# A change to a kernel

A Trainium2 kernel in Tile for eight cores. Each change is traced through the code before it is run; then its result is given, and at the end why.

## The inputs

From the reference program:

~~~python
D_MODEL = 1024
BATCH = 1
SEQ = 2048
DEPTH = 1
GRID_W = 64
CTX_LEN = 256
N_FOURIER_GROUPS = 4
FOURIER_GROUP_DIM = 128
FOURIER_WIDTH = N_FOURIER_GROUPS * FOURIER_GROUP_DIM
NA_HEADS = 8
HEAD_DIM = 64
NA_WIDTH = NA_HEADS * HEAD_DIM
IN_WIDTH = FOURIER_WIDTH + 3 * NA_WIDTH
WIN_ROWS = 8
WIN_COLS = 16
N_BRANCHES = 2
D_FF = 4 * D_MODEL
ROPE_THETA = 10000.0
NORM_EPS = 1e-6
N_MOD = 6
kernel_name = "hybrid_fourier_natten_dit_block"
_drawn_inputs = setup_float32
def setup_float32(seed: int = 0) -> dict:
    key = jax.random.key(0)
    ks = jax.random.split(key, 20)
    nrm = lambda k, shape, s: jax.random.normal(k, shape, jnp.float32) * s
    return {
        "x": nrm(ks[0], (BATCH, SEQ, D_MODEL), 1.0),
        "c": nrm(ks[1], (BATCH, D_MODEL), 1.0),
        "ctx": nrm(ks[2], (BATCH, CTX_LEN, D_MODEL), 1.0),
        "c_ctx": nrm(ks[3], (D_MODEL,), 1.0),
        "w_ada": nrm(ks[4], (DEPTH, D_MODEL, N_MOD * D_MODEL), D_MODEL ** -0.5),
        "b_ada": nrm(ks[5], (DEPTH, N_MOD * D_MODEL), 0.02),
        "norm1_g": 1.0 + nrm(ks[6], (DEPTH, D_MODEL), 0.02),
        "norm2_g": 1.0 + nrm(ks[7], (DEPTH, D_MODEL), 0.02),
        "w_in": nrm(ks[8], (DEPTH, D_MODEL, IN_WIDTH), D_MODEL ** -0.5),
        "q_norm_g": 1.0 + nrm(ks[9], (DEPTH, HEAD_DIM), 0.02),
        "k_norm_g": 1.0 + nrm(ks[10], (DEPTH, HEAD_DIM), 0.02),
        "rpb": nrm(ks[11], (DEPTH, NA_HEADS, 2 * WIN_ROWS - 1, 2 * WIN_COLS - 1), 0.1),
        "w_branch_gate": nrm(ks[12], (DEPTH, D_MODEL, N_BRANCHES * D_MODEL), D_MODEL ** -0.5),
        "w_fourier_out": nrm(ks[13], (DEPTH, FOURIER_WIDTH, D_MODEL), FOURIER_WIDTH ** -0.5),
        "w_attn_out": nrm(ks[14], (DEPTH, NA_WIDTH, D_MODEL), NA_WIDTH ** -0.5),
        "w_out": nrm(ks[15], (DEPTH, D_MODEL, D_MODEL), D_MODEL ** -0.5),
        "w_mlp1": nrm(ks[16], (DEPTH, D_MODEL, D_FF), D_MODEL ** -0.5),
        "w_mlp2": nrm(ks[17], (DEPTH, D_FF, D_MODEL), D_FF ** -0.5),
    }
def setup_float32(seed=0):
    import zlib
    import numpy as np
    out = dict(_drawn_inputs(seed))
    spreads = {}
    factors = {'norm1_g': 8.0, 'norm2_g': 3.38, 'q_norm_g': 8.0, 'k_norm_g': 8.0, 'rpb': 8.0}
    for name, (base, spread) in spreads.items():
        noise = np.random.default_rng([zlib.crc32(name.encode()), seed]).standard_normal(out[name].shape)
        drawn = base * np.exp(spread * noise) if base else spread * noise
        out[name] = __import__('jax').numpy.asarray(drawn.astype(out[name].dtype))
    for name, factor in factors.items():
        out[name] = (out[name] * factor).astype(out[name].dtype)
    return out
def setup_inputs():
    return {k: jnp.asarray(v).astype(jnp.bfloat16) for k, v in setup_float32(0).items()}
~~~

## The kernel

This version passes the check below. Parts that the changes do not touch are left out, as marked.

~~~python
import numpy as np
import concourse.bass as bass
from concourse import mybir
BF = mybir.dt.bfloat16
F16 = mybir.dt.float16
F32 = mybir.dt.float32
ALU = mybir.AluOpType
# ... lines 8 to 13 stand in the diff
        "ctx": (None, eight, None),
        "rpb": (None, eight, None, None),
    }
def _tables():
    p = np.arange(128)
    ident = np.eye(128, dtype=np.float16)
    block = (p[:, None] // 16 == p[None, :] // 16).astype(np.float16)
    d = np.arange(128)[:, None]
    rt = np.concatenate(
# ... lines 23 to 33 left out
    inner = np.where(row_ok[:, :, None] & col_ok[:, None, :], 0.0, -30000.0).reshape(128, 576)
# ... lines 35 to 44 left out
    rope = np.zeros((8, 128, 4, 256), np.float16)
# ... lines 46 to 50 left out
    sel = np.zeros((4, 4, 2), np.float16)
    for m in range(4):
        sel[m, m] = 1.0
    flip = np.zeros((128, 128), np.float16)
    flip[p, a * 64 + 63 - c] = 1.0
    return consts, masks, cs_t, rope, sel.reshape(4, 8), flip
def kernel(tc, ins, outs):
    nc = tc.nc
    consts_np, masks_np, cs_np, rope_np, sel_np, flip_np = _tables()
    t_consts = nc.inline_tensor(consts_np, name="t_consts")
    t_masks = nc.inline_tensor(masks_np, name="t_masks")
    t_cs = nc.inline_tensor(cs_np, name="t_cs")
    t_rope = nc.inline_tensor(rope_np, name="t_rope")
    t_sel = nc.inline_tensor(sel_np, name="t_sel")
    t_flip = nc.inline_tensor(flip_np, name="t_flip")
    w_in = ins["w_in"][0].rearrange("(k p) n -> p k n", p=128)
    w_gate = ins["w_branch_gate"][0].rearrange("(k p) n -> p k n", p=128)
    w_fo = ins["w_fourier_out"][0].rearrange("(k p) n -> p k n", p=128)
    w_ao = ins["w_attn_out"][0].rearrange("(k p) n -> p k n", p=128)
    w_out = ins["w_out"][0].rearrange("(k p) n -> p k n", p=128)
    w_1 = ins["w_mlp1"][0].rearrange("(k p) n -> p k n", p=128)
    w_2 = ins["w_mlp2"][0].rearrange("(k p) n -> p k n", p=128)
    w_ada = ins["w_ada"][0].rearrange("(p k) n -> p k n", k=8)
    b_ada = ins["b_ada"]
    out = outs[0][0].rearrange("(t r p) n -> p r t n", r=8, t=2)
    with (
# ... lines 77 to 83 stand in the diff
            cnt[0] += 1
            return pool.tile(shape, dt, name=f"{name}_{cnt[0]}", offset=int(off * KB))
        def mm(shape, dt=F32):
            return pp.tile(shape, dt, name="mm", tag="mm", bufs=3)
        def big(shape, dt=F32):
            return pp.tile(shape, dt, name="big", tag="big", bufs=2)
        def aux(shape, dt=F32):
            return pp.tile(shape, dt, name="aux", tag="aux", bufs=1)
# ... lines 92 to 96 left out
        chain = []
        def load(dst, src, behind=None):
            d = nc.sync.dma_start(out=dst, in_=src)
            if behind is not None:
                after(d, behind, "the exchange goes first")
            elif len(chain) >= 2:
                after(d, chain[-2], "short DMA queue")
            chain.append(d)
            return d
        xt = S("xt", [128, 2, 1024], BF, 160)
        hxT = S("hxT", [128, 8, 288], F16, 164)
        qT = S("qT", [64, 8, 256], F16, 168.5)
        kT = S("kT", [64, 8, 288], F16, 172.5)
        vT = S("vT", [64, 8, 288], F16, 177)
        th = S("th", [128, 16, 256], F16, 181.5)
        cst = S("cst", [128, 512], F16, 189.5)
        ident, block, rtab, ones = (cst[:, 128 * i : 128 * i + 128] for i in range(4))
        msk = S("msk", [128, 640], F16, 190.5)
        colmask, inner = msk[:, 0:64], msk[:, 64:640]
# ... lines 116 to 123 left out
        gn = S("gn", [128, 16], F32, sm + 0.5625)
        gqk = S("gqk", [128, 16], F32, sm + 0.625)
        modA = S("modA", [128, 16], F32, sm + 0.6875)
        st = S("st", [128, 16], F32, sm + 0.75)
        sel = S("sel", [4, 8], F16, sm + 0.8125)
        bT = S("bT", [2, 128], BF, sm + 0.875)
        bT2 = S("bT2", [4, 128], BF, 61.25)
        cT = S("cT", [128, 2, 8], BF, sm + 1.125)
        cE = S("cE", [128, 2, 8], F32, sm + 1.1875)
        epsb = S("epsb", [128, 2], F32, sm + 1.25)
        nmx = S("nmx", [128, 16], F32, sm + 1.3125)
# ... lines 135 to 166 stand in the diff
            replica_groups=GROUPS,
            shared_outs=[ad1all[:], ad2all[:], kT[:], vT[:], qT[:], pall[:], yrecv[:]],
            sems=7,
        ) as cc:
            s_ad1, s_ad2, s_k, s_q, s_v, s_p, s_y = cc.sems
            nc.scalar.activation(out=cE[:], in_=cT[:], func=AF.Exp, scale=-1.0)
            nc.vector.tensor_scalar(out=cE[:], in0=cE[:], scalar1=1.0, scalar2=None, op0=ALU.add)
            nc.vector.reciprocal(out=cE[:], in_=cE[:])
            nc.vector.tensor_tensor(
                out=sT[:].rearrange("p k c -> p c k"), in0=cE[:], in1=cT[:], op=ALU.mult
            )
            pa = aux([128, 4])
            for m in range(2):
# ... lines 180 to 184 left out
                nc.tensor.matmul(o, lhsT=bT[:], rhs=sel[0:2, 2 * m : 2 * m + 2], start=False, stop=True)
            nc.vector.tensor_copy(ad1[:], pa[:])
            n = cc.remote_dma_broadcast_einops(
                ad1all[:].rearrange("p r m c -> p r (m c)"), ad1[:], remote_sem=s_ad1, repeat="R p f -> S p R f"
# ... lines 189 to 204 stand in the diff
                )
                nc.scalar.activation(out=st[0:pn, a:b], in_=st[0:pn, a:b], func=AF.Exp, scale=-0.5)
            for t in range(2):
                nc.vector.tensor_scalar(
# ... lines 209 to 232 stand in the diff
                nc.vector.scalar_tensor_tensor(
# ... lines 234 to 295 stand in the diff
                for j in range(4):
                    nc.tensor.matmul(pss[:], lhsT=block, rhs=sqk[:, j], start=j == 0, stop=j == 3)
                lnv = S("lnv", [128, nt], F32, 138)
                rst = S("rst", [128, nt], F16, 139.25 if w else 140)
                nc.scalar.activation(out=lnv[:], in_=pss[:], func=AF.Ln, bias=epsb[:, 1:2])
                nc.scalar.activation(out=rst[:], in_=lnv[:], func=AF.Exp, scale=-0.5)
                T0, T1 = tabs[w]
                ro = S("ro", [128, 2, 2, nt], F16, 141 if w else 143.5)
                for hf, T in ((0, T0), (1, T1)):
                    m0 = S("m0", [128, 4, 256], F16, 146 + 2 * hf)
                    nc.vector.tensor_tensor(out=m0[:], in0=raw[:, :, 0:256], in1=T[:], op=ALU.mult)
                    mv = m0[:].rearrange("p (a b) t -> p a b t", b=2)
                    nc.vector.tensor_tensor(out=ro[:, :, hf, 0:256], in0=mv[:, :, 0], in1=mv[:, :, 1], op=ALU.add)
                if w:
                    for j in range(4):
                        nc.vector.tensor_scalar(
                            out=ro[:, j // 2, j % 2, 256:288], in0=raw[:, j, 256:288],
                            scalar1=gqk[:, 4 + j : 5 + j], scalar2=None, op0=ALU.mult,
                        )
                rv = ro[:].rearrange("p a b t -> p (a b) t")
                nc.vector.tensor_tensor(
                    out=rv, in0=rv, in1=rst[:].unsqueeze(1).to_broadcast([128, 4, nt]), op=ALU.mult
                )
                if w:
                    n = cc.remote_dma_broadcast_einops(kT[:], rv, remote_sem=s_k, rearrange=pat)
                    cc.wait_inc(s_k, n, acquire=[kT[:]])
                else:
                    n = cc.remote_dma_broadcast_einops(qT[:], rv, remote_sem=s_q, rearrange=pat)
                    cc.wait_inc(s_q, n, acquire=[qT[:]])
            fT = S("fT", [128, 4, 256], F16, 152.5)
            def four(g):
# ... lines 327 to 332 left out
                nc.scalar.copy(fT[:, g], ps[:])
            def gate(m):
                ps = mm([128, 256])
                for k in range(8):
                    nc.tensor.matmul(
                        ps[:], lhsT=wg[m // 4][:, k, 128 * (m % 4) : 128 * (m % 4) + 128], rhs=hxT[:, k, 0:256],
                        start=k == 0, stop=k == 7,
                    )
# ... lines 341 to 350 stand in the diff
            for t in range(2):
                ps = mm([128, 4, 128])
                for g in range(4):
                    nc.tensor.matmul(
                        ps[:, g], lhsT=fT[:, g].rearrange("p (m e) -> p e m", e=2)[:, t], rhs=rtab,
                        start=True, stop=True,
                    )
                nc.scalar.copy(pq[:, t, 0:260].rearrange("p (g l) -> p g l", g=4), ps[:, :, 0:65])
                nc.vector.tensor_copy(pq[:, t, 260:512].rearrange("p (g l) -> p g l", g=4), ps[:, :, 65:128])
# ... lines 360 to 384 stand in the diff
            load(wad2[:], w_ada[:, :, bass.ds(pid * 512 + 2048, 512)])
            load(bT2[:], b_ada[0:1, bass.ds(pid * 512 + 2048, 512)].rearrange("o (m n) -> (o m) n", m=4))
            ao = S("ao", [128, 4, 1024], BF, 136)
            load(ao[:], w_ao)
# ... lines 389 to 396 stand in the diff
                    ptb[:, h, 0:7].rearrange("p a b -> p (a b)"), lhsT=flip[:],
                    rhs=tbf[:, 7 * h : 7 * h + 7].rearrange("p a b -> p (a b)"), start=True, stop=True,
                )
            tb = S("tb", [128, 14, 64], F16, 20)
            nc.scalar.copy(tb[:].rearrange("p (h a) b -> p h a b", h=2), ptb[:, :, 0:7])
            bE = {}
            for e, (t, i0) in enumerate(((0, 6), (1, 4), (14, 2), (15, 0))):
                bE[t] = S("bE", [128, 768], F16, 1.75 + 1.5 * e)
                nc.vector.memset(bE[t][:, 512:768], 0.0)
                nc.vector.tensor_tensor(
                    out=bE[t][:, 0:512].rearrange("p (a b) -> p a b", a=8), in0=tb[:, i0 : i0 + 8],
# ... lines 408 to 417 stand in the diff
            for u in range(16):
                nc.tensor.transpose(
                    pv[:, u], vT[:, u % 8, 128 * (u // 8) : 128 * (u // 8) + 128], ident[0:64, 0:64]
                )
            vc = S("vc", [64, 8, 32], F16, 36)
            nc.vector.tensor_copy(vc[:], vT[:, :, 256:288])
            for u in range(2):
                nc.tensor.transpose(
                    pv2[:, u], vc[:, 4 * u : 4 * u + 4].rearrange("d r t -> d (r t)"), ident[0:64, 0:64]
# ... lines 427 to 495 stand in the diff
                    out=yout[:, t], in0=pys[:, t % 8], scalar1=rsum[:, 16 + t : 17 + t], scalar2=None, op0=ALU.mult
                )
            eo = [S("eo", [128, 512], F16, 29 + e) for e in range(2)]
            yfT = S("yfT", [128, 4, 256], F16, 32)
            def seq(e):
                ps = mm([128, 512])
                for h, (c0, c1) in enumerate(((0, 260), (260, 512))):
                    for r in range(8):
                        nc.tensor.matmul(
                            ps[:, c0:c1], lhsT=csb[:, r, e, h], rhs=pall[:, r, e, c0:c1], start=r == 0, stop=r == 7
# ... lines 506 to 521 left out
            def flip_y(t, yf):
                pt = mm([128, 4, 128], F16)
# ... lines 524 to 527 left out
            def merge_f(m):
                ps = mm([128, 256])
                for k in range(4):
                    nc.tensor.matmul(
                        ps[:], lhsT=fo[:, k, 128 * m : 128 * m + 128], rhs=yfT[:, k], start=k == 0, stop=k == 3
                    )
                nc.vector.scalar_tensor_tensor(
                    out=uf[:, m], in0=th[:, m], scalar=1.0, in1=ps[:], op0=ALU.add, op1=ALU.mult
                )
            def ada2():
                pa = mm([128, 8])
                for m in range(4):
# ... lines 540 to 544 left out
                    nc.tensor.matmul(o, lhsT=bT2[:], rhs=sel[:, 2 * m : 2 * m + 2], start=False, stop=True)
                nc.vector.tensor_copy(ad2[:], pa[:].rearrange("p (m c) -> p m c", c=2)[:, :, 0])
                n = cc.remote_dma_broadcast_einops(
                    ad2all[:].rearrange("p m (h f) -> p (m h) f", h=2), ad2[:], remote_sem=s_ad2,
# ... lines 549 to 555 stand in the diff
            fill[8].append(lambda: yfs.update({0: spread(0), 1: spread(1)}))
# ... lines 557 to 590 stand in the diff
                        out=dg[:, w, k], in0=ident, scalar1=ad2all[:, col, k : k + 1], scalar2=f, op0=ALU.mult,
                        op1=ALU.mult,
                    )
                for h in range(2):
                    ps = mm([128, 512])
                    nc.tensor.matmul(
                        ps[:], lhsT=ones, rhs=dg[:, w, 4 * h : 4 * h + 4].rearrange("p a b -> p (a b)"),
# ... lines 598 to 607 left out
            for t in range(2):
                pt = mm([128, 4, 128], F16)
# ... lines 610 to 615 left out
        for m in range(8):
# ... lines 617 to 622 left out
            nc.vector.scalar_tensor_tensor(
                out=ua[:], in0=th[:, 8 + m], scalar=1.0, in1=ps[:], op0=ALU.add, op1=ALU.mult
            )
            nc.vector.tensor_tensor(out=mg[:, m], in0=uf[:, m], in1=ua[:], op=ALU.add)
# ... lines 627 to 637 stand in the diff
            ps = mm([128, nt])
            for k in range(8):
                nc.tensor.matmul(
                    ps[:], lhsT=w1[m // 4][:, k, 128 * (m % 4) : 128 * (m % 4) + 128], rhs=h2T[:, k, t0:t1],
                    start=k == 0, stop=k == 7,
                )
            rl = S("rl", [128, 256], BF, 186.5 + 0.5 * (m % 2))
            nc.scalar.activation(out=rl[:, 0:nt], in_=ps[:], func=AF.Relu)
            nc.vector.tensor_tensor(out=aT[m // 8][:, m % 8, t0:t1], in0=rl[:, 0:nt], in1=rl[:, 0:nt], op=ALU.mult)
        def wout(t):
            for h in range(2):
# ... lines 649 to 657 left out
                sq = S("sq2", [128, 512], F16, 180.5 + h)
# ... lines 659 to 671 left out
        def flip_x(t, xh2):
            pt = aux([128, 8, 128], F16)
            for k in range(8):
                nc.tensor.transpose(pt[:, k], xh2[:, 128 * k : 128 * k + 128], ident)
            for k in range(8):
                if k % 2:
                    nc.scalar.activation(
                        out=h2T[:, k, 128 * t : 128 * t + 128], in_=pt[:, k], func=AF.Identity,
                        scale=mod2[:, k : k + 1], bias=ad2all[:, 1, k : k + 1],
                    )
                else:
                    nc.vector.tensor_scalar(
# ... lines 684 to 717 stand in the diff
~~~

## The check

Each version is built for the chip and then run in the instruction-level simulator with its race detector on. The run must end, and the outputs must be finite and agree with the reference within bounds. A version can fail by a data race, a semaphore race, a deadlock, NaN or inf, wrong values, a read of memory that it has not written, or a refusal by the build. The simulator fills memory that was never written with NaN and refuses most reads of bytes that still belong to an earlier tile. Tile gives a tile its slot at its first write; tiles of one tag take their slots in the order in which the code first writes them, while other ready work may be reordered; a deadlock over slots is found when the kernel is built.

## Change 1, to the kernel above

~~~diff
--- before.py
+++ after.py
@@ -8,6 +8,7 @@
 AF = mybir.ActivationFunctionType
 KB = 1024
 GROUPS = [list(range(8))]
+ENGINES = {getattr(mybir.EngineType, e) for e in ("PE", "SP", "Pool", "DVE", "Activation")}
 def input_shard_spec():
     eight = ("core_a", "core_b", "hbm")
     return {
@@ -77,7 +78,7 @@
         tc.sbuf_pool(name="sb", bufs=1) as pool,
         tc.psum_pool(name="ps", bufs=1) as pp,
         tc.tile_pool(name="dr", bufs=1, space=bass.MemoryType.DRAM) as dpool,
-        tc.manual_schedule(engines={mybir.EngineType.PE, mybir.EngineType.SP, mybir.EngineType.Pool}),
+        tc.manual_schedule(engines=ENGINES),
     ):
         cnt = [0]
         def S(name, shape, dt, off):
@@ -135,32 +136,29 @@
         rsum = S("rsum", [128, 32], F32, sm + 1.375)
         gn_r = S("gn_r", [16, 128], BF, sm + 1.5)
         gq_r = S("gq_r", [8, 16], BF, sm + 1.75)
+        nc.scalar.dma_start(out=cT[:, 0], in_=ins["c"][0].rearrange("(p k) -> p k", k=8))
+        nc.scalar.dma_start(out=cT[:, 1], in_=ins["c_ctx"].rearrange("(p k) -> p k", k=8))
+        nc.scalar.preload_act_table_set("natural_log_exp_and_others")
         pid = nc.sync.partition_id()
-        pida = nc.scalar.partition_id()
         wad1 = S("wad1", [128, 8, 256], BF, 64)
         nc.sync.dma_start(out=wad1[:], in_=w_ada[:, :, bass.ds(pid * 256, 256)])
-        nc.scalar.dma_start(out=cT[:, 0], in_=ins["c"][0].rearrange("(p k) -> p k", k=8))
-        nc.scalar.dma_start(out=cT[:, 1], in_=ins["c_ctx"].rearrange("(p k) -> p k", k=8))
         for a in range(2):
-            nc.scalar.dma_start(out=xt[:, a], in_=ins["x"][0][bass.ds(pida * 128 + 1024 * a, 128)])
+            nc.sync.dma_start(out=xt[:, a], in_=ins["x"][0][bass.ds(pid * 128 + 1024 * a, 128)])
         nc.sync.dma_start(
             out=bT[:], in_=b_ada[0:1, bass.ds(pid * 256, 256)].rearrange("o (m n) -> (o m) n", m=2)
         )
-        nc.sync.dma_start(out=sel[:], in_=t_sel[:, :])
         ct = S("ct", [32, 1024], BF, 128)
-        nc.sync.dma_start(out=ct[:], in_=ins["ctx"][0])
-        nc.sync.dma_start(out=cst[:], in_=t_consts[:, :])
-        nc.scalar.preload_act_table_set("natural_log_exp_and_others")
-        win = {}
-        for idx, g in enumerate((2, 1, 3, 0)):
-            win[g] = S("win", [128, 8, 512], BF, 8 * idx)
-        chain.append(nc.sync.dma_start(out=win[3][:], in_=w_in[:, :, 1536:2048]))
+        nc.scalar.dma_start(out=ct[:], in_=ins["ctx"][0])
+        nc.scalar.dma_start(out=sel[:], in_=t_sel[:, :])
+        nc.scalar.dma_start(out=cst[:], in_=t_consts[:, :])
         nc.sync.dma_start(out=gn_r[0:8], in_=ins["norm1_g"][0].rearrange("(r c) -> r c", r=8))
         nc.sync.dma_start(out=gn_r[8:16], in_=ins["norm2_g"][0].rearrange("(r c) -> r c", r=8))
         nc.sync.dma_start(out=gq_r[0:4], in_=ins["q_norm_g"][0].rearrange("(j i) -> j i", j=4))
         nc.sync.dma_start(out=gq_r[4:8], in_=ins["k_norm_g"][0].rearrange("(j i) -> j i", j=4))
-        rope = S("rope", [128, 4, 256], F16, 157)
-        nc.sync.dma_start(out=rope[:], in_=t_rope[bass.ds(pid, 1)][0])
+        win = {}
+        for idx, g in enumerate((2, 1, 3, 0)):
+            win[g] = S("win", [128, 8, 512], BF, 8 * idx)
+        chain.append(nc.sync.dma_start(out=win[3][:, 0:4], in_=w_in[:, 0:4, 1536:2048]))
         nc.vector.memset(epsb[:, 0:1], 1e-6)
         nc.vector.memset(epsb[:, 1:2], 64e-6)
         with tc.collective(
@@ -189,16 +187,49 @@
             )
             first = cc.last_trigger
             cc.wait_inc(s_ad1, n, acquire=[ad1all[:]])
-            for g in (2, 1, 0):
-                load(win[g][:], w_in[:, :, 512 * g : 512 * g + 512], behind=first if g == 2 else None)
+            load(win[3][:, 4:8], w_in[:, 4:8, 1536:2048], behind=first)
+            rope = S("rope", [128, 4, 256], F16, 157)
+            load(rope[:], t_rope[bass.ds(pid, 1)][0])
+            load(win[2][:], w_in[:, :, 1024:1536])
+            rp = S("rp", [15, 128], BF, 56)
+            rps = S("rps", [15, 31], BF, 56.25)
+            load(rps[:], ins["rpb"][0, 0])
+            load(win[1][:], w_in[:, :, 512:1024])
+            rpd = dpool.tile([15, 128], BF, name="rpd")
+            nc.gpsimd.memset(rp[:], 0.0)
+            nc.gpsimd.tensor_copy(rp[:, 48:79], rps[:])
+            load(rpd[:], rp[:])
+            load(win[0][:], w_in[:, :, 0:512])
+            flip = S("flip", [128, 128], F16, 56.5)
+            load(flip[:], t_flip[:, :])
+            load(msk[:], t_masks[:, :])
+            tbf = S("tbf", [128, 14, 64], BF, 57)
+            for a in range(2):
+                src = bass.AP(rpd[:].tensor, rpd[:].offset + (1 - a) * 128, [[1, 64], [128, 14], [1, 64]])
+                load(tbf[64 * a : 64 * a + 64], src)
             wg = [S("wg", [128, 8, 512], BF, off) for off in (64, 72, 80, 88)]
             load(wg[0][:], w_gate[:, :, 0:512])
+            grep = S("grep", [8, 8, 16], BF, 61)
+            nc.vector.tensor_copy(grep[:], gq_r[:].unsqueeze(1).to_broadcast([8, 8, 16]))
+            pg = aux([128, 24])
+            nc.tensor.matmul(pg[:, 0:16], lhsT=gn_r[:], rhs=ident[0:16, 0:16], start=True, stop=True)
+            nc.tensor.matmul(
+                pg[:, 16:24], lhsT=grep[:].rearrange("p a b -> p (a b)"), rhs=ident[0:8, 0:8], start=True, stop=True
+            )
             sq = S("sq", [128, 1024], F16, 130)
+            sqx = S("sqx", [128, 1024], F16, 136)
             xh = S("xh", [128, 2, 1024], F16, 132)
             ch = S("ch", [32, 1024], F16, 138)
-            for t in range(2):
-                nc.scalar.activation(out=sq[:], in_=xt[:, t], func=AF.Square, accum_out=st[:, t : t + 1])
+            nc.scalar.activation(out=sq[:], in_=xt[:, 0], func=AF.Square, accum_out=st[:, 0:1])
+            nc.vector.tensor_tensor_reduce(
+                out=sqx[:], in0=xt[:, 1], in1=xt[:, 1], scale=1.0, scalar=0.0, op0=ALU.mult, op1=ALU.add,
+                accum_out=st[:, 1:2],
+            )
             nc.scalar.activation(out=sq[0:32], in_=ct[:], func=AF.Square, accum_out=st[0:32, 2:3])
+            nc.vector.tensor_copy(gn[:], pg[:, 0:16])
+            nc.vector.tensor_copy(gqk[:, 0:4], pg[:, 16:20])
+            nc.vector.tensor_scalar(out=gqk[:, 4:8], in0=pg[:, 20:24], scalar1=8.0, scalar2=None, op0=ALU.mult)
+            nc.vector.tensor_scalar(out=gqk[:, 8:16], in0=gqk[:, 0:8], scalar1=-1.0, scalar2=None, op0=ALU.mult)
             for a, b, pn in ((0, 2, 128), (2, 3, 32)):
                 nc.scalar.activation(
                     out=st[0:pn, a:b], in_=st[0:pn, a:b], func=AF.Ln, scale=1.0 / 1024, bias=epsb[0:pn, 0:1]
@@ -209,24 +240,15 @@
                     out=xh[:, t], in0=xt[:, t], scalar1=st[:, t : t + 1], scalar2=None, op0=ALU.mult
                 )
             nc.vector.tensor_scalar(out=ch[:], in0=ct[:], scalar1=st[0:32, 2:3], scalar2=None, op0=ALU.mult)
-            px = big([128, 8, 256], F16)
+            px = [mm([128, 4, 256], F16) for _ in range(2)]
             pc = mm([128, 8, 32], F16)
             for t in range(2):
                 for k in range(8):
-                    nc.tensor.transpose(px[:, k, 128 * t : 128 * t + 128], xh[:, t, 128 * k : 128 * k + 128], ident)
+                    nc.tensor.transpose(
+                        px[k // 4][:, k % 4, 128 * t : 128 * t + 128], xh[:, t, 128 * k : 128 * k + 128], ident
+                    )
             for k in range(8):
                 nc.tensor.transpose(pc[:, k], ch[:, 128 * k : 128 * k + 128], ident[0:32, 0:32])
-            grep = S("grep", [8, 8, 16], BF, 61)
-            nc.vector.tensor_copy(grep[:], gq_r[:].unsqueeze(1).to_broadcast([8, 8, 16]))
-            pg = mm([128, 24])
-            nc.tensor.matmul(pg[:, 0:16], lhsT=gn_r[:], rhs=ident[0:16, 0:16], start=True, stop=True)
-            nc.tensor.matmul(
-                pg[:, 16:24], lhsT=grep[:].rearrange("p a b -> p (a b)"), rhs=ident[0:8, 0:8], start=True, stop=True
-            )
-            nc.vector.tensor_copy(gn[:], pg[:, 0:16])
-            nc.vector.tensor_copy(gqk[:, 0:4], pg[:, 16:20])
-            nc.vector.tensor_scalar(out=gqk[:, 4:8], in0=pg[:, 20:24], scalar1=8.0, scalar2=None, op0=ALU.mult)
-            nc.vector.tensor_scalar(out=gqk[:, 8:16], in0=gqk[:, 0:8], scalar1=-1.0, scalar2=None, op0=ALU.mult)
             shf = ad1all[:, 0:4].rearrange("p r m c -> p (r m) c")
             scl = ad1all[:, 4:8].rearrange("p r m c -> p (r m) c")
             for c in range(2):
@@ -234,62 +256,82 @@
                     out=modA[:, 8 * c : 8 * c + 8], in0=scl[:, :, c], scalar=1.0, in1=gn[:, 0:8],
                     op0=ALU.add, op1=ALU.mult,
                 )
-            for k in range(8):
-                if k % 2 == 0:
-                    nc.vector.tensor_scalar(
-                        out=hxT[:, k, 0:256], in0=px[:, k], scalar1=modA[:, k : k + 1], scalar2=shf[:, k, 0:1],
-                        op0=ALU.mult, op1=ALU.add,
-                    )
-                else:
-                    nc.scalar.activation(
-                        out=hxT[:, k, 0:256], in_=px[:, k], func=AF.Identity, scale=modA[:, k : k + 1],
-                        bias=shf[:, k, 0:1],
-                    )
+            for k in range(4):
                 nc.vector.tensor_scalar(
-                    out=hxT[:, k, 256:288], in0=pc[:, k], scalar1=modA[:, 8 + k : 9 + k], scalar2=shf[:, k, 1:2],
+                    out=hxT[:, k, 0:256], in0=px[0][:, k], scalar1=modA[:, k : k + 1], scalar2=shf[:, k, 0:1],
                     op0=ALU.mult, op1=ALU.add,
+                )
+                if k == 0:
+                    hc = S("hc", [128, 8, 32], F32, 130)
+                    nc.vector.tensor_tensor(
+                        out=hc[:], in0=pc[:], in1=modA[:, 8:16].unsqueeze(2).to_broadcast([128, 8, 32]), op=ALU.mult
+                    )
+                    nc.vector.tensor_tensor(
+                        out=hxT[:, :, 256:288], in0=hc[:], in1=shf[:, :, 1:2].to_broadcast([128, 8, 32]), op=ALU.add
+                    )
+                nc.scalar.activation(
+                    out=hxT[:, 4 + k, 0:256], in_=px[1][:, k], func=AF.Identity, scale=modA[:, 4 + k : 5 + k],
+                    bias=shf[:, 4 + k, 0:1],
                 )
             pat = "R (S i) j c -> S (i j) R c"
             vr = S("vr", [128, 4, 288], F16, 150)
-            for j in range(4):
-                ps = mm([128, 288])
-                for k in range(8):
-                    nc.tensor.matmul(
-                        ps[:], lhsT=win[3][:, k].rearrange("p (q j) -> p j q", j=4)[:, j], rhs=hxT[:, k],
-                        start=k == 0, stop=k == 7,
-                    )
-                nc.scalar.copy(vr[:, j], ps[:])
-            n = cc.remote_dma_broadcast_einops(vT[:], vr[:], remote_sem=s_v, rearrange=pat)
-            cc.wait_inc(s_v, n, acquire=[vT[:]])
+            pv4 = [big([128, 2, 512]) for _ in range(2)]
+            for k in range(8):
+                for j in range(4):
+                    nc.tensor.matmul(
+                        pv4[j // 2][:, j % 2, 0:288], lhsT=win[3][:, k].rearrange("p (q j) -> p j q", j=4)[:, j],
+                        rhs=hxT[:, k], start=k == 0, stop=k == 7,
+                    )
+            for h in range(2):
+                nc.scalar.copy(vr[:, 2 * h : 2 * h + 2], pv4[h][:, :, 0:288])
             wperm, tabs = {}, {}
-            for w, g, off in ((1, 2, 32), (0, 1, 40)):
+            def permute(g, off):
                 wperm[g] = S("wperm", [128, 8, 4, 8, 16], BF, off)
                 for k in range(8):
                     nc.vector.tensor_copy(
                         wperm[g][:, k].rearrange("p j h i -> p h j i"),
                         win[g][:, k].rearrange("p (h j i) -> p h j i", h=8, j=4),
                     )
+            def tables(w):
                 T0 = S("T0", [128, 4, 256], F16, 48 + 4 * w)
                 T1 = S("T1", [128, 4, 256], F16, 50 + 4 * w)
                 for a in range(2):
                     for T, jj, src, neg in ((T0, 0, 0, 0), (T0, 1, 1, 1), (T1, 0, 1, 0), (T1, 1, 0, 0)):
                         j = 2 * a + jj
-                        nc.vector.tensor_scalar(
+                        nc.gpsimd.tensor_scalar(
                             out=T[:, j], in0=rope[:, 2 * a + src],
                             scalar1=gqk[:, 8 * neg + 4 * w + j : 8 * neg + 4 * w + j + 1], scalar2=None, op0=ALU.mult,
                         )
                 tabs[w] = (T0, T1)
+            permute(2, 32)
+            tables(1)
+            n = cc.remote_dma_broadcast_einops(vT[:], vr[:], remote_sem=s_v, rearrange=pat)
+            cc.wait_inc(s_v, n, acquire=[vT[:]])
+            tables(0)
+            permute(1, 40)
             def project(w, g):
                 nt = 288 if w else 256
                 raw = S("raw", [128, 4, nt], F16, 128 if w else 130.5)
                 sqk = S("sqk", [128, 4, nt], BF, 133 if w else 135.5)
                 wp = wperm[g][:].rearrange("p k j h i -> p k j (h i)")
+                if w:
+                    pk = [mm([128, nt]) for _ in range(3)] + [aux([128, nt])]
+                    for k in range(8):
+                        for j in range(4):
+                            nc.tensor.matmul(
+                                pk[j][:], lhsT=wp[:, k, j], rhs=hxT[:, k, 0:nt], start=k == 0, stop=k == 7
+                            )
                 for j in range(4):
-                    ps = mm([128, nt])
-                    for k in range(8):
-                        nc.tensor.matmul(ps[:], lhsT=wp[:, k, j], rhs=hxT[:, k, 0:nt], start=k == 0, stop=k == 7)
+                    if w:
+                        ps = pk[j]
+                    else:
+                        ps = big([128, nt])
+                        for k in range(8):
+                            nc.tensor.matmul(ps[:], lhsT=wp[:, k, j], rhs=hxT[:, k, 0:nt], start=k == 0, stop=k == 7)
                     nc.scalar.copy(raw[:, j], ps[:])
                     nc.vector.tensor_tensor(out=sqk[:, j], in0=raw[:, j], in1=raw[:, j], op=ALU.mult)
+                    if not w and j == 1:
+                        rotate(1, *kp)
                 return raw, sqk, nt
             def rotate(w, raw, sqk, nt):
                 pss = aux([128, nt])
@@ -341,10 +383,9 @@
                 nc.scalar.activation(out=th[:, m], in_=ps[:], func=AF.Tanh, scale=0.5)
             kp = project(1, 2)
             qp = project(0, 1)
-            rotate(1, *kp)
             four(0)
+            rotate(0, *qp)
             four(1)
-            rotate(0, *qp)
             four(2)
             four(3)
             pq = S("pq", [128, 2, 512], F16, 155)
@@ -360,25 +401,11 @@
             n = cc.remote_dma_broadcast_einops(pall[:], pq[:], remote_sem=s_p, repeat="R p a f -> S p R a f")
             cc.wait_inc(s_p, n, acquire=[pall[:]])
             p_sent = cc.last_trigger
-            flip = S("flip", [128, 128], F16, 56.5)
-            load(flip[:], t_flip[:, :])
-            load(msk[:], t_masks[:, :])
-            rp = S("rp", [15, 128], BF, 56)
-            rps = S("rps", [15, 31], BF, 56.25)
-            load(rps[:], ins["rpb"][0, 0])
-            nc.vector.memset(rp[:], 0.0)
-            nc.vector.tensor_copy(rp[:, 48:79], rps[:])
-            rpd = dpool.tile([15, 128], BF, name="rpd")
-            load(rpd[:], rp[:])
-            tbf = S("tbf", [128, 14, 64], BF, 57)
-            for a in range(2):
-                src = bass.AP(rpd[:].tensor, rpd[:].offset + (1 - a) * 128, [[1, 64], [128, 14], [1, 64]])
-                load(tbf[64 * a : 64 * a + 64], src)
             load(wg[1][:], w_gate[:, :, 512:1024])
-            load(wg[2][:], w_gate[:, :, 1024:1536])
-            load(wg[3][:], w_gate[:, :, 1536:2048])
+            load(wg[2][:], w_gate[:, :, 1024:1536], behind=p_sent)
             csb = S("csb", [128, 8, 2, 2, 128], F16, 96)
             load(csb[:].rearrange("p a b c d -> p (a b c d)"), t_cs[bass.ds(pid, 1)][0])
+            load(wg[3][:], w_gate[:, :, 1536:2048])
             fo = S("fo", [128, 4, 1024], BF, 128)
             load(fo[:], w_fo)
             wad2 = S("wad2", [128, 8, 512], BF, 104)
@@ -389,8 +416,6 @@
             wo = S("wo", [128, 8, 1024], BF, 144)
             for h in range(2):
                 load(wo[:, :, 512 * h : 512 * h + 512], w_out[:, :, 512 * h : 512 * h + 512])
-            gate(0)
-            gate(1)
             ptb = big([128, 2, 8, 64])
             for h in range(2):
                 nc.tensor.matmul(
@@ -408,10 +433,51 @@
                     in1=colmask.unsqueeze(1).to_broadcast([128, 8, 64]), op=ALU.add,
                 )
             bI = S("bI", [128, 832], F16, 0)
-            nc.vector.memset(bI[:, 576:832], 0.0)
-            nc.vector.tensor_tensor(
-                out=bI[:, 0:576], in0=tb[:, 2:11].rearrange("p a b -> p (a b)"), in1=inner, op=ALU.add
-            )
+            nc.vector.memset(bI[:, 512:768], 0.0)
+            for c0, c1, i0 in ((0, 512, 0), (512, 576, 768)):
+                nc.vector.tensor_tensor(
+                    out=bI[:, i0 : i0 + c1 - c0],
+                    in0=tb[:, 2 + c0 // 64 : 2 + c1 // 64].rearrange("p a b -> p (a b)"), in1=inner[:, c0:c1],
+                    op=ALU.add,
+                )
+            gate(0)
+            gate(1)
+            yout = S("yout", [128, 16, 64], F16, 27)
+            live = {}
+            def geom(t):
+                edge = t in bE
+                return edge, 768 if edge else 832, min(max(t - 2, 0), 12)
+            def score(t):
+                edge, nk, b0 = geom(t)
+                bias = bE[t] if edge else bI
+                ps = big([128, 1024])
+                qs = qT[:, t % 8, 128 * (t // 8) : 128 * (t // 8) + 128]
+                cuts = [b0, 8, b0 + 4] if b0 < 8 < b0 + 4 else [b0, b0 + 4]
+                for u0, u1 in zip(cuts, cuts[1:]):
+                    h, r0 = u0 // 8, u0 % 8
+                    nc.tensor.matmul(
+                        ps[:, 128 * (u0 - b0) : 128 * (u1 - b0)], lhsT=qs,
+                        rhs=kT[:, r0 : r0 + u1 - u0, 128 * h : 128 * h + 128], start=True, stop=True,
+                    )
+                if not edge:
+                    h, r0 = (b0 + 4) // 8, (b0 + 4) % 8
+                    nc.tensor.matmul(
+                        ps[:, 768:832], lhsT=qs, rhs=kT[:, r0, 128 * h : 128 * h + 64], start=True, stop=True
+                    )
+                nc.tensor.matmul(ps[:, 512:768], lhsT=qs, rhs=kT[:, :, 256:288], start=True, stop=True)
+                sc = S("sc", [128, 832], F32, 8 + 3.5 * (t % 2))
+                nc.vector.tensor_tensor_reduce(
+                    out=sc[:, 0:nk], in0=ps[:, 0:nk], in1=bias[:, 0:nk], scale=-1.0, scalar=3.0e38, op0=ALU.add,
+                    op1=ALU.min, accum_out=nmx[:, t : t + 1],
+                )
+                pr = S("pr", [128, 832], F16, 16 + 1.75 * (t % 2))
+                nc.scalar.activation(
+                    out=pr[:, 0:nk], in_=sc[:, 0:nk], func=AF.Exp, scale=-1.0, bias=nmx[:, t : t + 1],
+                    accum_out=rsum[:, t : t + 1],
+                )
+                live[t] = pr
+            score(0)
+            score(1)
             vtok = S("vtok", [128, 18, 64], F16, 24)
             pv = mm([128, 16, 64], F16)
             pv2 = aux([128, 2, 64], F16)
@@ -427,69 +493,30 @@
                 )
             nc.vector.tensor_copy(vtok[:, 0:16], pv[:])
             nc.vector.tensor_copy(vtok[:, 16:18], pv2[:])
-            yout = S("yout", [128, 16, 64], F16, 27)
-            live = {}
-            def geom(t):
-                edge = t in bE
-                return edge, 512 if edge else 576, 128 * min(max(t - 2, 0), 12)
-            def score(t):
-                edge, nl, k0 = geom(t)
-                nk = nl + 256
-                bias = bE[t] if edge else bI
-                ps = big([128, 1024])
-                qs = qT[:, t % 8, 128 * (t // 8) : 128 * (t // 8) + 128]
-                b0 = k0 // 128
-                cuts = [b0, 8, b0 + 4] if b0 < 8 < b0 + 4 else [b0, b0 + 4]
-                for u0, u1 in zip(cuts, cuts[1:]):
-                    h, r0 = u0 // 8, u0 % 8
-                    nc.tensor.matmul(
-                        ps[:, 128 * (u0 - b0) : 128 * (u1 - b0)], lhsT=qs,
-                        rhs=kT[:, r0 : r0 + u1 - u0, 128 * h : 128 * h + 128], start=True, stop=True,
-                    )
-                if not edge:
-                    h, r0 = (b0 + 4) // 8, (b0 + 4) % 8
-                    nc.tensor.matmul(
-                        ps[:, 512:576], lhsT=qs, rhs=kT[:, r0, 128 * h : 128 * h + 64], start=True, stop=True
-                    )
-                nc.tensor.matmul(ps[:, nl:nk], lhsT=qs, rhs=kT[:, :, 256:288], start=True, stop=True)
-                sc = S("sc", [128, 832], F32, 8 + 3.5 * (t % 2))
-                nc.vector.tensor_tensor_reduce(
-                    out=sc[:, 0:nk], in0=ps[:, 0:nk], in1=bias[:, 0:nk], scale=-1.0, scalar=3.0e38, op0=ALU.add,
-                    op1=ALU.min, accum_out=nmx[:, t : t + 1],
-                )
-                pr = S("pr", [128, 832], F16, 16 + 1.75 * (t % 2))
-                nc.scalar.activation(
-                    out=pr[:, 0:nk], in_=sc[:, 0:nk], func=AF.Exp, scale=-1.0, bias=nmx[:, t : t + 1],
-                    accum_out=rsum[:, t : t + 1],
-                )
-                live[t] = pr
             def flip_p(t):
-                edge, nl, k0 = geom(t)
+                edge, nk, b0 = geom(t)
                 pr = live[t]
                 pt = mm([128, 7, 128], F16)
-                cols = [(128 * u, 128) for u in range(4)]
-                cols += [] if edge else [(512, 64)]
-                cols += [(nl, 128), (nl + 128, 128)]
-                for u, (c0, w) in enumerate(cols):
-                    nc.tensor.transpose(pt[0:w, u], pr[:, c0 : c0 + w], ident)
+                for u in range(6):
+                    nc.tensor.transpose(pt[:, u], pr[:, 128 * u : 128 * u + 128], ident)
+                if not edge:
+                    nc.tensor.transpose(pt[0:64, 6], pr[:, 768:832], ident)
                 pT = S("pT", [128, 7, 128], F16, 19.5 + 1.75 * (t % 2))
-                if edge:
-                    nc.vector.tensor_copy(pT[:, 0:6], pt[:, 0:6])
-                else:
-                    nc.vector.tensor_copy(pT[:, 0:4], pt[:, 0:4])
-                    nc.scalar.copy(pT[0:64, 4], pt[0:64, 4])
-                    nc.vector.tensor_copy(pT[:, 5:7], pt[:, 5:7])
-                live[t] = (pT, cols)
+                nc.vector.tensor_copy(pT[:, 0:6], pt[:, 0:6])
+                if not edge:
+                    nc.vector.tensor_copy(pT[0:64, 6], pt[0:64, 6])
+                live[t] = pT
             def values(t):
-                edge, nl, k0 = geom(t)
-                pT, cols = live.pop(t)
+                edge, nk, b0 = geom(t)
+                pT = live.pop(t)
+                units = [b0, b0 + 1, b0 + 2, b0 + 3, 16, 17] + ([] if edge else [b0 + 4])
                 if t % 8 == 0:
                     live["y"] = aux([128, 8, 64])
                 pys = live["y"]
-                for u, (c0, w) in enumerate(cols):
-                    vi = k0 // 128 + u if c0 < nl else 16 + (c0 - nl) // 128
-                    nc.tensor.matmul(
-                        pys[:, t % 8], lhsT=pT[0:w, u], rhs=vtok[0:w, vi], start=u == 0, stop=u == len(cols) - 1
+                for u, vi in enumerate(units):
+                    w = 64 if u == 6 else 128
+                    nc.tensor.matmul(
+                        pys[:, t % 8], lhsT=pT[0:w, u], rhs=vtok[0:w, vi], start=u == 0, stop=u == len(units) - 1
                     )
                 nc.vector.reciprocal(out=rsum[:, 16 + t : 17 + t], in_=rsum[:, t : t + 1])
                 nc.vector.tensor_scalar(
@@ -549,7 +576,7 @@
                     repeat="R p f -> S p R f",
                 )
                 cc.wait_inc(s_ad2, n, acquire=[ad2all[:]])
-            fill = {t: [lambda t=t: gate(t + 2)] for t in range(14)}
+            fill = {t: [lambda t=t: gate(t + 2)] for t in range(12)}
             fill[6].append(lambda: seq(0))
             fill[7].append(lambda: seq(1))
             yfs = {}
@@ -557,34 +584,31 @@
             fill[9].append(lambda: flip_y(0, yfs[0]))
             fill[10].append(lambda: flip_y(1, yfs[1]))
             fill[11].append(ada2)
-            fill[14] = [lambda: merge_f(0), lambda: merge_f(1)]
-            fill[15] = [lambda: merge_f(2), lambda: merge_f(3)]
-            score(0)
+            fill[12] = [lambda: merge_f(0)]
+            fill[13] = [lambda: merge_f(1)]
+            fill[14] = [lambda: merge_f(2)]
+            fill[15] = [lambda: merge_f(3), lambda: merge_f(4)]
             for t in range(16):
-                if t < 15:
-                    score(t + 1)
-                if t >= 1:
-                    values(t - 1)
+                flip_p(t)
+                if t < 14:
+                    score(t + 2)
                 for f in fill[t]:
                     f()
-                flip_p(t)
-            merge_f(4)
-            values(15)
+                values(t)
             n = cc.remote_dma_broadcast_einops(
                 yrecv[:], yout[:], remote_sem=s_y, rearrange="R p (a S) f -> S p a R f"
             )
             cc.wait_inc(s_y, n, acquire=[yrecv[:]])
             y_sent = cc.last_trigger
+            w1, w2 = [], {}
+            for g in range(8):
+                w1.append(S("w1", [128, 8, 512], BF, (64, 72, 96, 112, 120, 80, 104, 88)[g]))
+                load(w1[g][:], w_1[:, :, 512 * g : 512 * g + 512], behind=y_sent if g == 4 else None)
+            gate(14)
+            gate(15)
             nc.scalar.preload_act_table_set("natural_log_exp_and_others")
-            w1, w2 = [], {}
-            def load1(g):
-                off = (64, 72, 0, 8, 16, 24, 32, 40)[g]
-                w1.append(S("w1", [128, 8, 512], BF, off))
-                load(w1[g][:], w_1[:, :, 512 * g : 512 * g + 512], behind=y_sent if g == 0 else None)
-            for g in range(6):
-                load1(g)
             gb = S("gb", [128, 2, 1024], F32, 48)
-            dg = S("dg", [128, 2, 8, 128], F16, 104)
+            dg = S("dg", [128, 2, 8, 128], F16, 44)
             for w, (col, f) in enumerate(((0, 0.5), (3, 1.0))):
                 for k in range(8):
                     nc.vector.tensor_scalar(
@@ -627,11 +651,9 @@
         x2 = S("x2", [128, 2, 1024], F32, 172.5)
         h2T = S("h2T", [128, 8, 256], F16, 164)
         aT = [S("aT", [128, 8, 256], BF, 128 + 4 * q) for q in range(4)]
-        load1(6)
-        load1(7)
         for g in range(8):
             h, q = g // 4, g % 4
-            w2[g] = S("w2", [128, 8, 512], BF, (80, 88, 96, 104, 112, 120, 144, 152)[g])
+            w2[g] = S("w2", [128, 8, 512], BF, (0, 8, 16, 24, 32, 40, 144, 152)[g])
             load(w2[g][:], w_2[:, 8 * q : 8 * q + 8, 512 * h : 512 * h + 512])
         def hidden(m, t0, t1):
             nt = t1 - t0
@@ -684,34 +706,54 @@
                         out=h2T[:, k, 128 * t : 128 * t + 128], in0=pt[:, k], scalar1=mod2[:, k : k + 1],
                         scalar2=ad2all[:, 1, k : k + 1], op0=ALU.mult, op1=ALU.add,
                     )
+        def hidden_tok(t):
+            for g in range(2):
+                ps = big([128, 512])
+                for k in range(8):
+                    nc.tensor.matmul(
+                        ps[:], lhsT=h2T[:, k, 128 * t : 128 * t + 128], rhs=w1[g][:, k], start=k == 0, stop=k == 7
+                    )
+                rt = S("rt", [128, 512], BF, 56 + g)
+                nc.scalar.activation(out=rt[:], in_=ps[:], func=AF.Relu)
+                at = S("at", [128, 512], BF, 58 + g + 2 * t)
+                nc.vector.tensor_tensor(out=at[:], in0=rt[:], in1=rt[:], op=ALU.mult)
+                toks[t, g] = at
+        def flip_a(t):
+            for g in range(2):
+                pt = mm([128, 4, 128], BF)
+                for u in range(4):
+                    nc.tensor.transpose(pt[:, u], toks[t, g][:, 128 * u : 128 * u + 128], identb)
+                nc.vector.tensor_copy(aT[0][:, 4 * g : 4 * g + 4, 128 * t : 128 * t + 128], pt[:])
+        toks = {}
+        identb = S("identb", [128, 128], BF, 163.5)
+        nc.vector.tensor_copy(identb[:], ident)
         xa = wout(0)
         xb = wout(1)
         flip_x(0, xa)
-        for m in range(8):
-            hidden(m, 0, 128)
+        hidden_tok(0)
         flip_x(1, xb)
-        for m in range(8):
-            hidden(m, 128, 256)
-        for m in range(8, 32):
+        flip_a(0)
+        hidden_tok(1)
+        for m in range(8, 12):
             hidden(m, 0, 256)
-        orecv = [S("orecv", [128, 8, 512], BF, 8 * q) for q in range(4)]
-        with tc.collective(replica_groups=GROUPS, shared_outs=[o[:] for o in orecv], sems=4) as cc:
-            for h in range(2):
-                for t in range(2):
-                    ps = big([128, 512])
-                    for k in range(32):
-                        nc.tensor.matmul(
-                            ps[:], lhsT=aT[k // 8][:, k % 8, 128 * t : 128 * t + 128], rhs=w2[4 * h + k // 8][:, k % 8],
-                            start=k == 0, stop=k == 31,
-                        )
-                    cs_ = slice(512 * h, 512 * h + 512)
-                    of = S("of", [128, 512], F32, 56 + 2 * (t % 2))
-                    nc.vector.tensor_tensor(out=of[:], in0=ps[:], in1=gb[:, 1, cs_], op=ALU.mult)
-                    ob = S("ob", [128, 512], BF, 32 + (2 * h + t))
-                    nc.vector.tensor_tensor(out=ob[:], in0=of[:], in1=x2[:, t, cs_], op=ALU.add)
-                    q = 2 * h + t
-                    n = cc.remote_dma_broadcast_einops(
-                        orecv[q][:], ob[:], remote_sem=cc.sems[q], repeat="R p f -> S p R f"
-                    )
-                    cc.wait_inc(cc.sems[q], n, acquire=[orecv[q][:]])
-                    nc.sync.dma_start(out=out[:, :, t, cs_], in_=orecv[q][:])
+        flip_a(1)
+        for m in range(12, 32):
+            hidden(m, 0, 256)
+        pieces = [(0, 0, 512, 0), (0, 0, 512, 1), (1, 0, 512, 0), (1, 0, 256, 1), (1, 256, 512, 1)]
+        orecv = [S("orecv", [128, 8, c1 - c0], BF, 64 + 8 * q) for q, (_, c0, c1, _) in enumerate(pieces)]
+        with tc.collective(replica_groups=GROUPS, shared_outs=[o[:] for o in orecv], sems=5) as cc:
+            for q, (h, c0, c1, t) in enumerate(pieces):
+                ps = big([128, c1 - c0])
+                for k in range(32):
+                    nc.tensor.matmul(
+                        ps[:], lhsT=aT[k // 8][:, k % 8, 128 * t : 128 * t + 128],
+                        rhs=w2[4 * h + k // 8][:, k % 8, c0:c1], start=k == 0, stop=k == 31,
+                    )
+                cs_ = slice(512 * h + c0, 512 * h + c1)
+                of = S("of", [128, c1 - c0], F32, 56 + 2 * (q % 2))
+                nc.vector.tensor_tensor(out=of[:], in0=ps[:], in1=gb[:, 1, cs_], op=ALU.mult)
+                ob = S("ob", [128, c1 - c0], BF, 104 + q)
+                nc.vector.tensor_tensor(out=ob[:], in0=of[:], in1=x2[:, t, cs_], op=ALU.add)
+                n = cc.remote_dma_broadcast_einops(orecv[q][:], ob[:], remote_sem=cc.sems[q], repeat="R p f -> S p R f")
+                cc.wait_inc(cc.sems[q], n, acquire=[orecv[q][:]])
+                nc.sync.dma_start(out=out[:, :, t, cs_], in_=orecv[q][:])
~~~

### Trace

1. Hunks in order.
 - ENGINES and `manual_schedule`: all five engines keep written order.
 - Head DMAs move between SP and ACT, and win[3] is loaded in two halves.
 - Load order changes. rp/rps/rpd/tbf/flip move forward, and memset/copy of rp go to Pool. pg moves from mm to aux. sqx is new at 136.
 - px becomes two mm tiles, hc is new at 130, V accumulates in two big tiles, and K in three mm plus one aux. tables() runs on Pool, and rotate(1) runs inside the Q projection.
 - wg/csb loads are reordered, bI/score/flip_p/values take a new column order, and gate and merge_f fills shift.
 - w1/w2/dg get new offsets, and gate(14) and gate(15) follow the w1 loads.
 - hidden_tok/flip_a are new, with identb at 163.5, rt at 56 and 57, and at at 58 to 61.
 - The tail has five pieces, orecv at 64 and up, ob at 104 and up, and five semaphores.

2. PSUM slots at the front. mm is 3 banks, big is 2 × 2 banks, aux is 1: eight in all. px[0] and px[1] are 4·256·2 = 2048 B each, and pc is 512 B, so the three mm slots fill exactly. The aux order is pa, pg, pk[3], pss. pg is drained by the copies to gn and gqk before pk[3] is written, and pk[3] is drained by `nc.scalar.copy(raw[:, j], ps[:])` at j = 3, before pss. No cycle.

3. Do the interleaved groups clear one another's bits? pv4[j // 2][:, j % 2, 0:288] starts at byte 0 or 2048, so each j has its own bank, and the pk tiles each have a bank. The Trainium skill's PSUM page says `first_mm` clears only the bank it writes. Closed. hc reads one PSUM input, pc, and modA is in SBUF, so the operand rule holds.

4. Pool operands. `nc.gpsimd.tensor_scalar` reads rope and gqk and writes T, all SBUF. The memset and copy of rp are SBUF too, and rps is loaded before `rp[:, 48:79]`. gqk is filled by DVE before tables(1) is reached. Closed.

5. Front SBUF overlaps.
 - sqx is 136 to 138 and ch starts at 138; xh ends at 136.
 - hc is 130 to 131, over sq, whose two uses are over.
 - raw for K is 128 to 130.25, after ct and hc are read. raw for Q starts at 130.5.
 - flip is 56.5 to 56.75, tbf 57 to 58.75, T1 for w=1 ends at 56.
 - `kp` is assigned before project(0, 1) reaches `rotate(1, *kp)`.

6. Attention columns. For t = 0: edge, nk = 768, b0 = 0, units 0..3, 16, 17. For t = 7: b0 = 5, cuts [5, 8, 9], last half unit 9 in columns 768:832. For t = 13: b0 = 11, unit 15. For t = 15: b0 = 12, units 12..15. bI holds 512 local, 256 zeros, then 64 from tb row 10 and inner[512:576], which matches the scores. pT[0:64, 6] is written on the non-edge path that reads it with w = 64. The 768:832 matmul and the 512:768 matmul share a bank but neither accumulates, so the cleared bits cost nothing.

7. Attention rings. score(0) and score(1) precede the loop; trip t does flip_p(t), then score(t + 2), whose pr has the offset just read. Trip 13 issues score(15), trip 15 none. pT is 19.5 to 23 and tb 20 to 21.75; tb is last read for bI, before flip_p(0). The pys aux tiles begin at t = 0 and 8, after pv2 is copied. Closed.

8. Does w1[7] at 88 block gate(14), which reads wg[3] at 88 and is written later? The load is on SP, and `gate(14)` and `gate(15)` are on PE with ACT. SP waits for the release of wg[3], which follows gate(15). Neither gate needs w1[7], so SP waits and PE goes on. No cycle. This shows the rule to use below: the first write of a new tile waits for every access of the earlier tile, even one written later in the code.

9. Late offsets. dg is 44 to 48, over wperm[1]; w2[5] at 40 follows it on SP. at spans 58 to 62 and rt 56 to 58. orecv at 64, 72, 80, 88 and 96 covers w1 tiles read before the collective; ob at 104 covers w1[6]. The five pieces cover h = 0 and 1, t = 0 and 1 with no gap, and five sems serve five pieces. Closed.

10. identb. `identb = S("identb", [128, 128], BF, 163.5)` covers 163.5 to 163.75 KiB. Which tile owns it? `xt = S("xt", [128, 2, 1024], BF, 160)` is 2·1024·2 = 4096 B, so 160 to 164. Byte 3584 of xt is xt[:, 1, 768]; identb takes xt[:, 1, 768:896]. The other neighbours do not reach it: wo ends at 160 and h2T begins at 164.

11. Is xt dead by then? The final sum is `in0=of[:], in1=x2[:, t, cs_]`, so x2 carries the residual stream. x2 is allocated just ahead of w2 and is used after wout, so wout is the place that fills it. The input x enters SBUF only by the head DMAs to xt in the printed lines; no later printed load fetches it, xh is scaled and its bytes 132 to 136 went to fo and ao. The body of wout (lines 649 to 657) is left out. The residual has no other printed source, so a read of xt[:, 1] in wout(1) is an inference from these lines, not a quotation.

12. Effect of that read. The order is `nc.vector.tensor_copy(identb[:], ident)`, then `xa = wout(0)`, then `xb = wout(1)`. By the rule in step 8, identb's first write, on DVE, waits for xt's last access in wout(1). With DVE now in ENGINES, no DVE instruction of wout can pass the identb copy. If the residual add is on DVE it sits behind the copy that waits for it. If it is on another engine, it depends on gated sums that DVE would normally form. The wait closes on itself, unlike step 8, where the waiter was SP alone.

13. Weighing. Steps 2 to 9 close. One fault remains: identb claims bytes of xt before the residual add. It would be met at build as a slot cycle, ahead of any run. The doubt is the unseen body of wout; if it takes x from elsewhere, xt is dead and the version would pass. The forecast is a deadlock found by the build.

Verdict before the run: it deadlocks (chance of passing: 32 in 100).

### Result

The version deadlocked.

~~~text
concourse.bass_interp.DeadlockException: Deadlock detected!
Tile identb_179_1505 (needed by I-1506, InstTensorCopy from kernel.py::729) is waiting for a slot of tag 'offset=167424 bytes=256 bufs=1 align_bytes=32' of pool 'sb' (bufs=1); live tiles on the bytes of that tag's free slots: xt_1_104.
Tile orecv_218_1967 (needed by I-1972, InstRemoteDMABroadcastHostgenTriggerAnt from kernel.py::744) is waiting for a slot of tag 'offset=65536 bytes=8192 bufs=1 align_bytes=32' of pool 'sb' (bufs=1); all of that tag's slots are held by w1_144_1318.
Tile orecv_219_1968 (needed by I-1972, InstRemoteDMABroadcastHostgenTriggerAnt from kernel.py::744) is waiting for a slot of tag 'offset=73728 bytes=8192 bufs=1 align_bytes=32' of pool 'sb' (bufs=1); all of that tag's slots are held by w1_145_1320.
Tile orecv_220_1969 (needed by I-1972, InstRemoteDMABroadcastHostgenTriggerAnt from kernel.py::744) is waiting for a slot of tag 'offset=81920 bytes=8192 bufs=1 align_bytes=32' of pool 'sb' (bufs=1); all of that tag's slots are held by w1_149_1328.
Tile orecv_221_1970 (needed by I-1972, InstRemoteDMABroadcastHostgenTriggerAnt from kernel.py::744) is waiting for a slot of tag 'offset=90112 bytes=4096 bufs=1 align_bytes=32' of pool 'sb' (bufs=1); live tiles on the bytes of that tag's free slots: w1_151_1332.
Tile orecv_222_1971 (needed by I-1972, InstRemoteDMABroadcastHostgenTriggerAnt from kernel.py::744) is waiting for a slot of tag 'offset=98304 bytes=4096 bufs=1 align_bytes=32' of pool 'sb' (bufs=1); live tiles on the bytes of that tag's free slots: w1_146_1322.
Tile big_1538 (needed by I-1539, InstMatmult from kernel.py::673) is waiting for a slot of tag 'big' (without tag= or offset=, a tile's tag is its name) of pool 'ps' (bufs=2); all of that tag's slots are held by big_1507, big_1520.
[cut]
~~~

## Trying a fix

Steps 10 to 12 found it: `identb_179_1505`, at 167424 = 163.5 · 1024 for 256 bytes, waits for `xt_1_104`; its copy I-1506 precedes both `wout` calls on DVE. The `big` and `orecv` waits likely follow; the message is cut. The copy belongs after `xb = wout(1)`.

~~~diff
--- before.py
+++ after.py
@@ -727,7 +727,7 @@
         toks = {}
         identb = S("identb", [128, 128], BF, 163.5)
-        nc.vector.tensor_copy(identb[:], ident)
         xa = wout(0)
         xb = wout(1)
+        nc.vector.tensor_copy(identb[:], ident)
         flip_x(0, xa)
         hidden_tok(0)
~~~

After `wout(1)` the likely last reads of `xt` stand ahead of the copy, so the slot frees, and `identb` is still written before `flip_a(0)` reads it. No byte or bank is added. The left-out body of `wout` may place a tile at 163.5 KiB, and the late offsets, such as `at` up to 62 KiB and `orecv` from 64, may hide a second fault. Those printed overlaps close, so passing is likelier. Chance of passing: 85 in 100.

The patched version passed the check.

The pass confirms that `xt` is released once both `wout` calls stand ahead of the copy. It does not show which engine reads `xt`, and the patched version was not run on a chip. The try guessed at the omitted body of `wout`, marked as likely. The patch cures the fault for the check. It gives up an early copy on DVE, ahead of `wout`. By the printed order the copy could also stand directly before `flip_a(0)`; that was not run.

## Why change 1 failed

The message gives the deciding rule: a tile at a given offset gets its bytes only when every live tile on them is released. With DVE in `ENGINES`, later DVE instructions cannot pass the copy that waits for that release. The patch moves only the copy past both `wout` calls and passes, so the release of `xt` needs, directly or through another engine, a DVE instruction of those calls. Nothing printed before change 1 needed protection here: those lines have no `identb`, and DVE was not among the engines held to written order.

On a chip. The build stops while the instructions are being ordered, so no program exists and nothing reaches a chip.

The trace in hindsight. The forecast was right, with the right cause. Step 11 is false in one detail: "its bytes 132 to 136 went to fo and ao". `fo` covers 128 to 136 and `ao` starts at 136, so of these two only `fo` took those bytes, after `raw` and `sqk` had used most of them; the inference stands. Step 11 and the engine of the residual add in step 12 rested on the omitted body of `wout`. The result settles that `xt` was live at the copy; it does not show which engine adds the residual. The patched version passes with `gate(14)`, `w1[7]` and the offsets of `orecv`, `at` and `identb` unchanged, which supports the closings of steps 8 and 9.

To carry over. When a tile is added at a fixed offset and the engine of its first write keeps written order, check that no access of an earlier tile on those bytes is, or depends on, that write or a later instruction of that engine. An access written later in the code on another engine is allowed if it has no such dependence, as `gate(14)` and `gate(15)` show against the load of `w1[7]`.
